# A change to a kernel

A Trainium2 kernel in Tile. Each change is traced through the code before it is run; then its result is given, and at the end why.

## The inputs

From the reference program:

~~~python
D_MODEL = 1024
BATCH = 1
SEQ = 1024
DEPTH = 2
DEC_BATCH = 1
DEC_SEQ = 1024
PAST_LEN = 128
N_EVEN = (DEPTH + 1) // 2
N_ODD = DEPTH // 2
EPS = 1e-5
D_SSD = D_MODEL
SSD_HEAD_DIM = 64
SSD_HEADS = D_SSD // SSD_HEAD_DIM
SSD_GROUPS = 2
SSD_STATE = 64
SSD_CHUNK = 128
D_CONV = 5
CONV_CH = D_SSD + 2 * SSD_GROUPS * SSD_STATE
D_ATT = D_MODEL
DA_HEAD_DIM = 64
DA_HEADS = D_ATT // (2 * DA_HEAD_DIM)
Q_BLOCK = 128
N_BUCKETS = 32
MAX_DISTANCE = 128
IN_AB = D_SSD + CONV_CH + 2 * SSD_HEADS + 4 * D_ATT
D_AB = D_SSD + D_ATT
D_S5 = D_MODEL
S5_GROUP = 16
S5_GROUPS = D_S5 // S5_GROUP
S5_STATE = 64
IN_C = 2 * D_S5
kernel_name = 'hybrid_ssd_diffattn_s5_encoder'
_first_inputs = setup_inputs
_narrow_inputs = setup_inputs
~~~

The reference program's inputs, by name, type and shape:

~~~text
x_prompt: float32 [1, 1024, 1024]
x_sample: float32 [1, 1024, 1024]
norm_w: float32 [2, 1024]
final_norm_w: float32 [1024]
rel_bias: float32 [32, 8]
w_in_ab: float32 [1, 1024, 6432]
conv_w: float32 [1, 5, 1280]
conv_b: float32 [1, 1280]
ssd_dt_bias: float32 [1, 2, 16]
ssd_A_log: float32 [1, 2, 16]
ssd_D: float32 [1, 16]
ssd_norm_w: float32 [1, 1024]
diff_lambda: float32 [1, 4, 64]
diff_subln_w: float32 [1, 128]
w_out_ab: float32 [1, 2048, 1024]
w_in_c: float32 [1, 1024, 2048]
s5_lambda_re: float32 [1, 2, 64, 64]
s5_lambda_im: float32 [1, 2, 64, 64]
s5_log_dt: float32 [1, 2, 64]
s5_B_re: float32 [1, 64, 64, 16]
s5_B_im: float32 [1, 64, 64, 16]
s5_C_re: float32 [1, 2, 64, 16, 64]
s5_C_im: float32 [1, 2, 64, 16, 64]
s5_D: float32 [1, 1024]
w_glu: float32 [1, 1024, 1024]
b_glu: float32 [1, 1024]
w_out_c: float32 [1, 1024, 1024]
~~~

## The kernel

This version passes the check below. Parts that the changes do not touch are left out, as marked.

~~~python
import math
from contextlib import ExitStack, contextmanager
import numpy as np
import concourse.bass as bass
import concourse.bacc as bacc
import concourse.tile as tile
from concourse import mybir
from concourse.bass_utils import run_bass_kernel_spmd
from concourse.masks import make_identity
F32 = mybir.dt.float32
F32R = mybir.dt.float32r
BF16 = mybir.dt.bfloat16
I32 = mybir.dt.int32
AF = mybir.ActivationFunctionType
AL = mybir.AluOpType
AX = mybir.AxisListType
PSUM = bass.MemoryType.PSUM
DRAM = bass.MemoryType.DRAM
S = 1024
D = 1024
NT = 8
H_SSD = 16
H_ATT = 8
EPS = 1e-5
VPRIO = 1000000
EVD, EVS = 5, 7
SLATE = 400
EB, ACOMB = 4, 2
HFAST = True
WB, WR = 18, 4
TOPL = 2048
Z0, X0, DT0, Q0, K0, V0, G0 = 0, 1024, 2304, 2336, 3360, 4384, 5408
BUCKET_EDGES = (8, 12, 16, 23, 32, 46, 64, 91)
def bucket_onehot():
    rel = np.arange(-1023, 1024)
    n = np.abs(rel)
    b = np.where(n < 8, n, 7 + sum((n >= e).astype(np.int64) for e in BUCKET_EDGES))
    b = b + np.where(rel > 0, 16, 0)
    oh = np.zeros((32, TOPL), np.float32)
    oh[b, np.arange(2047)] = 1.0
    return oh
class Kern:
    def __init__(self, ctx, tc, ins, outs):
        self.ctx, self.tc, self.nc = ctx, tc, tc.nc
        self.i = ins
        self.outs = outs
        self.n = 0
        self.queue = []
        self.dram = ctx.enter_context(tc.tile_pool(name="dram", bufs=1, space=DRAM))
        self.const = ctx.enter_context(tc.tile_pool(name="const", bufs=1))
        self.wp = ctx.enter_context(tc.tile_pool(name="wp", bufs=1))
        self.ap_ = ctx.enter_context(tc.tile_pool(name="actp", bufs=1))
        self.io = ctx.enter_context(tc.tile_pool(name="io", bufs=1))
        self.ps = ctx.enter_context(tc.tile_pool(name="ps", bufs=1, space=PSUM))
    def nm(self, p):
        self.n += 1
        return f"{p}_{self.n}"
    def dt_(self, shape, name, dt=F32):
        return self.dram.tile(shape, dt, tag=name, name=name)
    def ct(self, shape, name, dt=F32):
        return self.const.tile(shape, dt, tag=name, name=name)
    def psq(self):
        return self.ps.tile([128, 512], F32, tag="q", name=self.nm("q"), bufs=3)
    def psv(self):
        return self.ps.tile([128, 512], F32, tag="pv", name=self.nm("pv"), bufs=1)
    def pst(self):
        return self.ps.tile([128, 512], F32, tag="tr", name=self.nm("tr"), bufs=2)
    def psd(self):
        t = self.cur["ps"]
        return self.ps.tile([128, 512], F32, tag=t, name=self.nm(t), bufs=2)
    def hot(self):
        return self.tc.high_priority(offset=0)
    @contextmanager
    def stream(self, vec, pool=None, bufs=0):
        old = getattr(self, "cur", None)
        self.cur = dict(ps="tr" if vec else "dn", px="v" if vec else "p", ev=(pool, bufs))
        if vec:
            with self.tc.high_priority(offset=VPRIO):
                yield
        else:
            yield
        self.cur = old
    def dma(self, out, in_):
        self.nc.sync.dma_start(out=out, in_=in_)
    def mm(self, out, l, r, start, stop):
        self.nc.tensor.matmul(out, lhsT=l, rhs=r, start=start, stop=stop)
    def tt(self, out, a, b, op, eng=None):
        (eng or self.nc.vector).tensor_tensor(out=out, in0=a, in1=b, op=op)
    def stt(self, out, a, sc, b, op0, op1):
        self.nc.vector.scalar_tensor_tensor(out=out, in0=a, scalar=sc, in1=b, op0=op0, op1=op1)
    def ts(self, out, a, s1, op0, s2=None, op1=None):
        if op1 is None:
            self.nc.vector.tensor_scalar(out=out, in0=a, scalar1=s1, scalar2=None, op0=op0)
        else:
            self.nc.vector.tensor_scalar(out=out, in0=a, scalar1=s1, scalar2=s2, op0=op0, op1=op1)
    def act(self, out, in_, func=AF.Copy, **kw):
        self.nc.scalar.activation(out=out, in_=in_, func=func, **kw)
    def tp(self, out, in_, n=128):
        self.nc.tensor.transpose(out, in_, self.ident[:n, :n])
    C4 = dict(ab=2, E=3, G=2, x=2, y=4)
    def c4(self, sp, tag, shape=(128, 1024)):
        n = int(np.prod(shape[1:]))
        t = sp.tile([128, 1028 if tag == "ab" else 1024], F32, tag=tag, name=self.nm(tag), bufs=self.C4[tag])
        t = t[:shape[0], :n]
        if len(shape) == 3:
            t = t.rearrange("p (a b) -> p a b", b=shape[2])
        return t
    def rsqrt(self, pool, src, n, mul, add, extra=None, tag="rs", fast=False):
        nc = self.nc
        tag = self.cur["px"] + tag
        x = pool.tile([128, n], F32, tag=tag + "x", name=self.nm("rsx"), bufs=2)
        i_ = pool.tile([128, n], I32, tag=tag + "i", name=self.nm("rsi"), bufs=2)
        y = pool.tile([128, n], F32, tag=tag + "y", name=self.nm("rsy"), bufs=2)
        u = pool.tile([128, n], F32, tag=tag + "u", name=self.nm("rsu"), bufs=2)
# ... lines 115 to 129 left out
        for _ in range(3):
# ... lines 131 to 137 left out
    def setup(self):
# ... lines 139 to 141 left out
        def mask(name, cm, pat, base):
            t = self.ct([128, 128], name)
            nc.gpsimd.affine_select(out=t, in_=self.ones, pattern=[[pat, 128]], channel_multiplier=cm,
                                    base=base, compare_op=AL.is_ge, fill=0.0)
            return t
# ... lines 147 to 174 left out
        with self.tc.tile_pool(name="lam", bufs=1) as p:
            lq = p.tile([128, 4, 64], F32, tag="lq", name="lq")
            self.dma(lq, i["diff_lambda"].rearrange("o a b -> o (a b)").to_broadcast([128, 256]))
            pr = p.tile([128, 2, 64], F32, tag="pr", name="lpr")
            self.tt(pr, lq[:, 0::2, :], lq[:, 1::2, :], AL.mult)
            sm = p.tile([128, 2], F32, tag="sm", name="lsm")
# ... lines 181 to 185 left out
    def setup_bias(self, pool):
        nc = self.nc
        oh = pool.tile([32, TOPL], F32, tag="oh", name="oh")
        self.dma(oh, self.i["onehot"])
        rb = pool.tile([32, 8], F32, tag="rb", name="rb")
        self.dma(rb, self.i["rel_bias"])
        bh = pool.tile([8, TOPL], F32, tag="bh", name="bh")
# ... lines 193 to 203 left out
    def tick(self):
        if self.queue:
            self.queue.pop(0)()
    def load_w(self, w, c0, k0=0):
        hi, lo = [], []
        for k in range(8):
            raw = self.wp.tile([128, 512], F32, tag="raw", name=self.nm("raw"), bufs=WR)
            self.dma(raw, w[k0 + k * 128:k0 + k * 128 + 128, c0:c0 + 512])
            h = self.wp.tile([128, 512], F32R, tag="whl", name=self.nm("wh"), bufs=WB)
            l = self.wp.tile([128, 512], F32R, tag="whl", name=self.nm("wl"), bufs=WB)
            self.act(h, raw)
            self.tt(l, raw, h.bitcast(F32), AL.subtract, self.nc.gpsimd)
            hi.append(h)
            lo.append(l)
        return hi, lo
    def slots(self):
        return [[None, None], [None, None]]
    def slot(self):
        return tuple(self.ap_.tile([128, 4, 512], F32R, tag="act", name=self.nm("ac"), bufs=8)
                     for _ in range(2))
    def load_half(self, sl, th, hf):
        for kq in range(2):
            a = self.slot()
            for n, part in enumerate(a):
                self.dma(part.bitcast(F32), th[n, hf][4 * kq:4 * kq + 4].rearrange("k p t -> p k t"))
            sl[kq][hf] = a
    def load_slots(self, th):
        sl = self.slots()
        for hf in range(2):
            self.load_half(sl, th, hf)
        return sl
    def store_T(self, th, t, kq, hl):
        c = slice((t % 4) * 128, (t % 4) * 128 + 128)
        for n in range(2):
            self.dma(th[n, t // 4][4 * kq:4 * kq + 4, :, c].rearrange("k p t -> p k t"), hl[n].bitcast(F32))
    def store_split(self, src, th, t, kq, scale=1.0, wcol=None):
        hl = [self.ev(F32R).rearrange("p (k t) -> p k t", t=128) for _ in range(2)]
        self.tr_split2(src, hl[0], hl[1], slice(0, 128), scale, wcol, self.psv)
        self.store_T(th, t, kq, hl)
    def mm_fm(self, out, sl, w, cb, hf):
        hi, lo = w
        c = slice(cb * 128, cb * 128 + 128)
        for k in range(8):
            ah, al = sl[k // 4][hf]
            wh, wl = hi[k][:, c], lo[k][:, c]
            self.mm(out, wh, ah[:, k % 4, :], k == 0, False)
            self.mm(out, wh, al[:, k % 4, :], False, False)
            self.mm(out, wl, ah[:, k % 4, :], False, k == 7)
    def mm_tm(self, out, sl, w, t):
        hi, lo = w
        c = slice((t % 4) * 128, (t % 4) * 128 + 128)
        for k in range(8):
            ah, al = sl[k // 4][t // 4]
            wh, wl = hi[k], lo[k]
            self.mm(out, ah[:, k % 4, c], wh, k == 0, False)
            self.mm(out, ah[:, k % 4, c], wl, False, False)
            self.mm(out, al[:, k % 4, c], wh, False, k == 7)
    def tr_split(self, src, kq, hi, lo, cols):
        p = self.pst().rearrange("p (k t) -> p k t", t=128)
        for k in range(4):
            self.tp(p[:, k, :], src[:, (kq * 4 + k) * 128:(kq * 4 + k) * 128 + 128])
        self.split(p, hi[:, :, cols], lo[:, :, cols])
    def split(self, p, hi, lo, scale=1.0):
        self.act(hi, p, AF.Copy, scale=scale)
        if scale == 1.0:
            self.tt(lo, p, hi.bitcast(F32), AL.subtract)
        else:
            self.stt(lo, p, scale, hi.bitcast(F32), AL.mult, AL.subtract)
    def sumsq(self, x, acc, j=None):
        if j is None:
            j = self.io.tile([128, x.free_size()], BF16, tag=self.cur["px"] + "junk", name=self.nm("junk"), bufs=1)
        self.act(j, x, AF.Square, accum_out=acc)
    def small(self, n, tag="sm"):
        return self.io.tile([128, n], F32, tag=self.cur["px"] + tag, name=self.nm(tag), bufs=4)
    def tr_split2(self, src, hi, lo, cols, scale=1.0, wcol=None, ps=None):
        p = (ps or self.psd)().rearrange("p (k t) -> p k t", t=128)
        for k in range(4):
            self.tp(p[:, k, :], src[:, k * 128:k * 128 + 128])
        if wcol is None:
            self.split(p, hi[:, :, cols], lo[:, :, cols], scale)
        else:
            q = src.rearrange("p (k t) -> p k t", t=128)
            self.tt(q, p, wcol.unsqueeze(2).to_broadcast([128, 4, 128]), AL.mult)
            self.act(hi[:, :, cols], q)
            self.tt(lo[:, :, cols], q, hi[:, :, cols].bitcast(F32), AL.subtract, self.nc.gpsimd)
    def norm_first(self, sl, x, nw, p):
        wb = p.tile([128, 1024], F32, tag="wb", name="wb", bufs=1)
        self.dma(wb, nw.unsqueeze(0).to_broadcast([128, 1024]))
        jk = p.tile([128, 1024], BF16, tag="jk", name="jk", bufs=1)
        for hf in range(2):
            a = [self.slot(), self.slot()]
            sl[0][hf], sl[1][hf] = a
            xt = p.tile([128, 4, 1024], F32, tag="xt", name=self.nm("xt"), bufs=2)
            ss = p.tile([128, 4], F32, tag="ss", name=self.nm("ss"), bufs=2)
# ... lines 298 to 302 left out
            for t in range(4):
                for kq in range(2):
# ... lines 305 to 310 left out
                    self.split(q, a[kq][0][:, :, o], a[kq][1][:, :, o])
    def norm_rows(self, sl, rows, nw, r, ps=None):
        x = {}
        def load(t):
            x[t] = [self.ev(), self.ev()]
            for kq in range(2):
                self.dma(x[t][kq], rows(t)[:, kq * 512:kq * 512 + 512])
        def one(t):
            hf, c = t // 4, slice((t % 4) * 128, (t % 4) * 128 + 128)
            if t % 4 == 0:
                sl[0][hf], sl[1][hf] = self.slot(), self.slot()
            for kq in range(2):
                self.ts(x[t][kq], x[t][kq], r(t), AL.mult)
                self.tr_split2(x[t][kq], sl[kq][hf][0], sl[kq][hf][1], c, wcol=nw[:, 4 * kq:4 * kq + 4], ps=ps)
        def first(t):
            with self.tc.high_priority(offset=VPRIO):
                if t == 0:
                    load(t)
                if t < 7:
                    load(t + 1)
                one(t)
        return [lambda t=t: first(t) for t in range(8)]
    def ev(self, dt=F32):
        pool, bufs = self.cur["ev"]
        return pool.tile([128, 512], dt, tag="ev", name=self.nm("ev"), bufs=bufs)
    def silu2(self, p, out):
        th = self.ev()
        self.act(th, p, AF.Tanh, scale=0.5)
        self.stt(out, th, 1.0, p, AL.add, AL.mult)
# ... lines 340 to 362 left out
        x1 = self.dt_([1024, 1024], f"x1{s}")
# ... lines 364 to 385 left out
    def conv(self, s, d, sp, x):
        dtT = x["dtT"] = self.c4(sp, "y", (32, 1024))
        self.dma(dtT, d["xr", 10][0:32])
        for b in (8, 9, 0, 1, 2, 3, 4, 5, 6, 7):
# ... lines 390 to 401 left out
            else:
                n = "BT" if b == 8 else "CT"
                o = x[n] = sp.tile([128, 1024], F32, tag=n, name=self.nm(n), bufs=1)
                oT = x["B"] = sp.tile([128, 8, 128], F32, tag="Bt", name=self.nm("Bt"), bufs=1) if b == 8 else x["B"]
# ... lines 406 to 416 left out
    def proj_qk(self, s, sl, d):
        w = self.i["w_in_ab"][0]
        for which, c0 in (("q", Q0), ("k", K0)):
            for blk in range(2):
                ww = self.load_w(w, c0 + blk * 512)
                for cb in range(4):
                    h = blk * 4 + cb
                    for hf in range(2):
# ... lines 425 to 432 left out
                        yield 5.2
    def proj_tm(self, s, sl, d, which, c0, nxt=None):
        w = self.i["w_in_ab"][0]
        for nb in range(2):
# ... lines 437 to 457 left out
    def ssd_dt(self, x, d, sp):
        nc = self.nc
        SH = (128, 2, 8, 16)
        def t(n, shape=SH):
            return sp.tile(list(shape), F32, tag="dt_" + n, name=self.nm(n), bufs=1)
# ... lines 463 to 469 left out
        for dr in range(2):
# ... lines 471 to 476 left out
        self.act(ef, ef, AF.Exp, scale=-1.0)
# ... lines 478 to 488 left out
        for dr in range(2):
# ... lines 490 to 492 left out
        def sums(lf, lb):
            p = self.pst()
            for dr, l in ((0, lf), (1, lb)):
                self.mm(p[:, dr * 128:dr * 128 + 128], l, a[:, dr].rearrange("p c h -> p (c h)"), True, True)
            return p[:, 0:256]
# ... lines 498 to 502 left out
        for dr in range(2):
            self.tp(p[:, dr * 128:dr * 128 + 128], acs[:, dr].rearrange("p c h -> p (c h)"))
        self.act(aT[:, 0:256], p[:, 0:256])
        for dr in range(2):
# ... lines 507 to 511 left out
        pv = p.rearrange("p (d c h) -> p d c h", d=2, h=16)
        for dr in range(2):
# ... lines 514 to 517 left out
    def load_x(self, d, c, sp):
        xc = self.c4(sp, "x", (128, 16, 64))
        self.dma(xc.rearrange("p h e -> p (h e)"), d["xs"][c].rearrange("p b e -> p (b e)"))
        return xc
    def ssd_state(self, x, xc, c, dr, sp):
        xw = self.c4(sp, "y", (128, 16, 64))
        self.tt(xw, xc, x["w"][:, dr, c].unsqueeze(2).to_broadcast([128, 16, 64]), AL.mult)
        p = self.pst()
        for g in range(2):
            self.mm(p[64 * g:64 * g + 64, :], x["B"][:, c, 64 * g:64 * g + 64],
                    xw[:, 8 * g:8 * g + 8, :], True, True)
        return p
    def ssd(self, s, x, d, sp):
# ... lines 531 to 533 left out
        for c in range(7, 0, -1):
# ... lines 535 to 537 left out
            Hn = sp.tile([128, 8, 64], F32, tag="Hf", name=self.nm("Hb"), bufs=2)
# ... lines 539 to 548 left out
        for c in range(8):
            xc = self.load_x(d, c, sp)
            ct = slice(c * 128, c * 128 + 128)
            M = []
            for g in range(2):
                hs = slice(8 * g, 8 * g + 8)
                gr = slice(64 * g, 64 * g + 64)
                AB = []
# ... lines 557 to 561 left out
                E = AB[1]
# ... lines 563 to 569 left out
                P = sp.tile([128, 2, 128], F32, tag="P", name=self.nm("P"), bufs=1)
                self.tt(P[:, 0, :], cb[:, 0:128], self.UI, AL.mult)
                self.tt(P[:, 1, :], cb[:, 0:128], self.LI, AL.mult)
                G = []
# ... lines 574 to 586 left out
            if c < 7:
                Hbc = sp.tile([128, 8, 64], F32, tag="Hbl", name=self.nm("Hbl"), bufs=1)
# ... lines 589 to 611 left out
            if c < 7:
                p = self.ssd_state(x, xc, c, 0, sp)
                pv = p.rearrange("p (h e) -> p h e", e=64)
                Hn = sp.tile([128, 8, 64], F32, tag="Hf", name=self.nm("Hf"), bufs=2)
# ... lines 616 to 629 left out
    def ssd_out(self, ys, c, yf, zt, sp):
# ... lines 631 to 634 left out
        for kq in range(2):
            hl = [sp.tile([128, 4, 128], F32R, tag="yhl", name=self.nm("yhl"), bufs=2) for _ in range(2)]
# ... lines 637 to 645 left out
    def head(self, s, h, d, hp):
# ... lines 647 to 649 left out
        for m in (1, 0):
            Kt[m] = hp.tile([128, 1024], F32R, tag="K", name=self.nm("K"), bufs=3)
# ... lines 652 to 655 left out
        V = {}
        for n in ("vh", "vl"):
            for q in range(2):
                v = hp.tile([128, 4, 128], F32R, tag="V", name=self.nm("V"), bufs=4)
                self.dma(v.bitcast(F32), d[n, nb][q * 4:q * 4 + 4, :, hc].rearrange("k p e -> p k e"))
                V[n, q] = v
        s0 = hp.tile([128, 8], F32, tag="s0", name=self.nm("s0"), bufs=2)
        for half in range(2):
            oall = hp.tile([128, 4, 128], F32, tag="oall", name=self.nm("oall"), bufs=2)
            ssq = hp.tile([128, 4], F32, tag="ssq", name=self.nm("ssq"), bufs=2)
            gt = hp.tile([128, 4, 128], F32, tag="gt", name=self.nm("gt"), bufs=2)
            w0 = 512 if half == 0 else 0
            Tb = hp.tile([128, 1408], F32, tag=f"Tb{half}", name=self.nm("Tb"), bufs=1)
            self.dma(Tb, bass.AP(tensor=tk.tensor, offset=tk.offset + 127 + w0, ap=[[TOPL - 1, 128], [1, 1408]]))
            self.dma(gt, d["g", nb][half * 4:half * 4 + 4, :, hc].rearrange("k p e -> p k e"))
            for blk in range(2):
                b = half * 2 + blk
                qc = slice(b * 256, b * 256 + 256)
                Q = []
                for m in range(2):
                    q = hp.tile([128, 256], F32R, tag=f"Q{m}", name=self.nm("Q"), bufs=2)
# ... lines 677 to 680 left out
                Ql = hp.tile([64, 2, 256], F32R, tag="Ql", name=self.nm("Ql"), bufs=2)
                self.dma(Ql.bitcast(F32), d["q", h][1, :, qc].rearrange("(m p) t -> p m t", m=2))
                wT = {}
                for q in range(2):
                    for n in ("h", "l"):
                        wT[n, q] = hp.tile([128, 4, 256], F32R, tag="wT", name=self.nm("wT"), bufs=4)
                for t2 in range(2):
                    t = b * 2 + t2
                    cq = slice(t2 * 128, t2 * 128 + 128)
                    E = []
                    st = hp.tile([128, 8], F32, tag="st", name=self.nm("st"), bufs=4)
                    for m in (1, 0):
                        e = hp.tile([128, 1024], F32, tag="e", name=self.nm("e"), bufs=EB)
# ... lines 694 to 727 left out
                oT = hp.tile([128, 256], F32, tag="oT", name=self.nm("oT"), bufs=1)
# ... lines 729 to 739 left out
    def head_out(self, ya, h, half, oall, ssq, s0, gt, hp):
        s2 = hp.tile([128, 4], F32, tag="s2", name=self.nm("s2"), bufs=2)
# ... lines 742 to 747 left out
        py = self.psv()
        for t4 in range(4):
# ... lines 750 to 754 left out
    def flush(self):
        if self.pending is not None:
            next(self.pending, None)
    def out0(self, s, d, part, x, sl1=None):
        sl = self.load_slots(d[("ys", "ya")[part]])
        if part == 1:
            ss = self.io.tile([128, 2, 8], F32, tag="oss", name=self.nm("oss"), bufs=2)
# ... lines 762 to 788 left out
    def s5_setup(self, p):
        nc, i = self.nc, self.i
        def t(n, shape, dt=F32, bufs=1):
            return p.tile(list(shape), dt, tag="m_" + n, name=self.nm(n), bufs=bufs)
        def by_pair(src_ps, dst):
            for gp in range(2):
                for dr in range(2):
                    nc.vector.tensor_copy(
                        out=dst[64 * gp:64 * gp + 64, dr, :].rearrange("p (a b) -> p a b", a=2),
                        in_=src_ps[:, dr * 64:dr * 64 + 64].rearrange("p (a g b) -> p a g b", a=2, g=2)[:, :, gp, :])
# ... lines 799 to 810 left out
        for gp in range(2):
# ... lines 812 to 815 left out
        def v():
            k[0] += 1
            return t(f"v{k[0]}", (128, 2, 32))
        mag, th, r, n = v(), v(), v(), v()
# ... lines 820 to 822 left out
        MG = 12582912.0
# ... lines 824 to 832 left out
        q2, sn, cs = v(), v(), v()
        self.tt(q2, r, r, AL.mult)
        def poly(out, co):
            self.ts(out, q2, co[0], AL.mult)
            for c in co[1:]:
                self.stt(out, out, c, q2, AL.add, AL.mult)
# ... lines 839 to 842 left out
        for _ in range(2):
# ... lines 844 to 848 left out
        pw = [t("pwr", (128, 2, 32, 9)), t("pwi", (128, 2, 32, 9))]
        nc.gpsimd.memset(pw[0][:, :, :, 0], 1.0)
        nc.gpsimd.memset(pw[1][:, :, :, 0], 0.0)
        ar, ai = pw[0][:, :, :, 1], pw[1][:, :, :, 1]
        self.tt(ar, mag, cs, AL.mult)
        self.tt(ai, mag, sn, AL.mult)
        t1, t2 = v(), v()
        for e in range(2, 9):
            br, bi = pw[0][:, :, :, e - 1], pw[1][:, :, :, e - 1]
            self.tt(t1, br, ar, AL.mult)
            self.tt(t2, bi, ai, AL.mult)
            self.tt(pw[0][:, :, :, e], t1, t2, AL.subtract)
            self.tt(t1, br, ai, AL.mult)
            self.tt(t2, bi, ar, AL.mult)
            self.tt(pw[1][:, :, :, e], t1, t2, AL.add)
        self.a8 = self.ct([128, 2, 2, 2, 16, 2], "a8")
        for dr in range(2):
            for a in range(2):
                pr = slice(16 * a, 16 * a + 16)
                for x in range(2):
                    nc.vector.tensor_copy(out=self.a8[:, a, 0, x, :, dr], in_=pw[0][:, dr, pr, 8])
                nc.vector.tensor_copy(out=self.a8[:, a, 1, 0, :, dr], in_=pw[1][:, dr, pr, 8])
                self.ts(self.a8[:, a, 1, 1, :, dr], pw[1][:, dr, pr, 8], -1.0, AL.mult)
# ... lines 872 to 874 left out
        self.tt(den, den, t1, AL.add)
        nc.vector.reciprocal(out=den, in_=den)
        self.ts(nr, ar, -1.0, AL.add)
        self.tt(t1, nr, lr, AL.mult)
        self.tt(t2, ai, li, AL.mult)
        self.tt(cr, t1, t2, AL.add)
        self.tt(cr, cr, den, AL.mult)
        self.tt(t1, ai, lr, AL.mult)
        self.tt(t2, nr, li, AL.mult)
        self.tt(ci, t1, t2, AL.subtract)
        self.tt(ci, ci, den, AL.mult)
# ... lines 886 to 909 left out
        tb = t("tb", (128, 32, 16))
        for dr in range(2):
# ... lines 912 to 934 left out
        self.MIN = [self.dt_([128, 2, 4, 128], f"MIN{k_}") for k_ in range(16)]
        self.MOUT = [self.dt_([128, 4, 4, 128], f"MOUT{k_}") for k_ in range(8)]
        NP = 4
        for q in range(32 // NP):
# ... lines 939 to 941 left out
                def pwk(x, lo, n, rev):
                    ap = pw[x][:, dr, pr, lo:lo + n]
                    if rev:
                        ap = ap[:, :, ::-1]
                    return ap.unsqueeze(3).to_broadcast([128, NP, n, 16])
# ... lines 947 to 985 left out
            for qq in range(NP // 2):
# ... lines 987 to 998 left out
                if qi % 8 == 0:
                    KA = t("KA", (128, 8, 240), bufs=2)
                KS = KA[:, qi % 8]
# ... lines 1002 to 1010 left out
        self.T = [self.dt_([16, 128, 2, 128], f"T{a}") for a in range(2)]
# ... lines 1012 to 1017 left out
    def proj_1(self, s, d, sl):
        for blk in range(4):
            ww = self.load_w(self.i["w_in_c"][0], blk * 512)
            for t in range(8):
                p = self.psd()
                self.mm_tm(p, sl, ww, t)
                o = self.ev()
                rows = slice(t * 128, t * 128 + 128)
                with self.hot():
                    if blk < 2:
# ... lines 1028 to 1030 left out
                if blk < 2:
                    self.dma(d["u", blk][rows], o)
                else:
                    self.dma(d["zc", blk - 2][rows], o)
                self.tick()
    def s5_in(self, s, a, d, sp):
        u = sp.tile([128, 32, 8, 16], F32, tag="u", name=self.nm("u"), bufs=1)
        for t in range(8):
            r = self.ev()
            self.dma(r, d["u", a].rearrange("(c t) f -> t c f", t=8)[t])
            self.nc.vector.tensor_copy(out=u[:, :, t, :], in_=r.rearrange("p (g c) -> p g c", c=16))
        U = u.rearrange("p g t c -> p g (t c)")
        for q in range(8):
            p = self.pst()
            for k in range(4):
                self.tp(p[:, k * 128:k * 128 + 128], U[:, 4 * q + k, :])
            self.act(U[:, 4 * q:4 * q + 4, :].rearrange("p g x -> p (g x)"), p)
            yield 0.5
        return U
    def s5_state(self, s, a, U, sp):
        nc = self.nc
        X = sp.tile([128, 2, 16, 2, 129], F32, tag="X", name=self.nm("X"), bufs=1)
        nc.gpsimd.memset(X[:, :, :, 0, 0], 0.0)
        nc.gpsimd.memset(X[:, :, :, 1, 128], 0.0)
        for gi in range(16):
            if gi % 2 == 0:
                m2 = sp.tile([128, 2, 4, 128], F32, tag="mio", name=self.nm("mi"), bufs=3)
                self.dma(m2, self.MIN[8 * a + gi // 2])
            mi = m2[:, gi % 2]
            p = self.psq().rearrange("p (x c) -> p x c", c=128)
            for gp in range(2):
                for x in range(4):
                    self.mm(p[64 * gp:64 * gp + 64, x, :], mi[:, x, 64 * gp:64 * gp + 64], U[:, 16 * gp + gi, :],
                            True, True)
            for dr in range(2):
                self.act(X[:, :, gi, dr, (1 - dr):(1 - dr) + 128], p[:, 2 * dr:2 * dr + 2, :])
            yield 1.0
        tb = sp.tile([128, 2, 2, 32], F32, tag="tb", name=self.nm("tb"), bufs=1)
        tv = tb.rearrange("p y x (g d) -> p y (x g) d", d=2)
        Xv = X.rearrange("p x g d c -> p (x g) (d c)")
        av = self.a8[:, a].rearrange("p y x g d -> p y (x g) d")
        def at(c):
            return Xv[:, :, c + 1:129 + 127 - c + 1:129 + 126 - 2 * c]
        for c in range(1, 127):
            old, new = at(c - 1), at(c)
            self.tt(tv, old.unsqueeze(1).to_broadcast([128, 2, 32, 2]), av, AL.mult)
            self.tt(new, new, tv[:, 0], AL.add)
            new = new.rearrange("p (x g) d -> p x g d", x=2)
            self.tt(new, new, tb[:, 1, ::-1, :].rearrange("p x (g d) -> p x g d", d=2), AL.add)
            if c % 4 == 3:
                yield 3.0
        return X
    def s5_out(self, s, a, U, X, d, sp):
        hrow = d["h"][a].rearrange("(c t) f -> c t f", t=8)
        for q in range(2):
            hb = {}
            for q4 in range(2):
                ps = [self.psq(), self.psq()]
                for k in range(4):
                    gi = q * 8 + q4 * 4 + k
                    if k % 2 == 0:
                        mo = sp.tile([128, 2, 4, 128], F32, tag="mio", name=self.nm("mo"), bufs=3)
                        self.dma(mo, self.MOUT[4 * a + gi // 4][:, gi % 4:gi % 4 + 2])
                        tm = sp.tile([128, 2, 2, 128], F32, tag="tm", name=self.nm("tm"), bufs=2)
                        self.dma(tm, self.T[a][gi:gi + 2].rearrange("g k b c -> k g b c"))
                    for gp in range(2):
                        rr = slice(64 * gp, 64 * gp + 64)
                        o = ps[gp].rearrange("p (t g c) -> p g t c", t=8, c=16)[:, k]
                        self.mm(o, U[:, 16 * gp + gi, :], tm[:, k % 2, gp, :], True, False)
                        for dr in range(2):
                            for ri in range(2):
                                self.mm(o, X[rr, ri, gi, dr, dr:dr + 128], mo[rr, k % 2, 2 * dr + ri, :], False,
                                        dr == 1 and ri == 1)
                for gp in range(2):
                    p = ps[gp]
                    w, h = self.ev(), self.ev()
                    self.act(w, p, AF.Square)
                    self.ts(w, w, 0.044715, AL.mult, 1.0, AL.add)
                    self.tt(w, w, p, AL.mult)
                    self.act(w, w, AF.Tanh, scale=math.sqrt(2.0 / math.pi))
                    self.stt(h, w, 1.0, p, AL.add, AL.mult)
                    hb[gp, q4] = h = h.rearrange("p (t x) -> p t x", t=8)
                    f0 = gp * 256 + q * 128 + q4 * 64
                    self.dma(hrow[:, :, f0:f0 + 64], h)
                yield 4.3
            for gp in range(2):
                kf = a * 4 + gp * 2 + q
                for hf in range(2):
                    p = self.pst()
                    for t4 in range(4):
                        for q4 in range(2):
                            self.mm(p[64 * q4:64 * q4 + 64, t4 * 128:t4 * 128 + 128], hb[gp, q4][:, hf * 4 + t4, :],
                                    self.ident, True, True)
                    hl = [self.ev(F32R), self.ev(F32R)]
                    self.split(p, hl[0], hl[1], 0.5)
                    for n in range(2):
                        self.dma(d["hg"][n, hf][kf], hl[n].bitcast(F32))
            yield 1.0
    def glu(self, s, d, big=None):
        sl = self.load_slots(d["hg"])
        ex = big or self.cur["ev"][0]
        ld = lambda: (ex.tile([128, 512], F32, tag="ld", name=self.nm("ld"), bufs=6) if big else self.ev())
        sy = None
        if big:
            sy = [[tuple(big.tile([128, 4, 512], F32R, tag="yc", name=self.nm("yc"), bufs=8) for _ in range(2))
                   for _ in range(2)] for _ in range(2)]
        late = []
        def store(y, t, nb):
            if big:
                c = slice((t % 4) * 128, (t % 4) * 128 + 128)
                self.tr_split2(y, sy[nb][t // 4][0], sy[nb][t // 4][1], c, 0.125, ps=self.psv)
            else:
                self.store_split(y, d["yc"], t, nb, 0.125)
        for nb in range(2):
            bg = ld()
            self.dma(bg, self.i["b_glu"][0:1, nb * 512:nb * 512 + 512].to_broadcast([128, 512]))
            ww = self.load_w(self.i["w_glu"][0], nb * 512)
            hrow = d["h"][nb].rearrange("(c t) f -> t c f", t=8)
            zrow = d["zc", nb].rearrange("(c t) f -> t c f", t=8)
            for t in range(8):
                h2, zc = ld(), ld()
                self.dma(h2, hrow[t])
                self.dma(zc, zrow[t])
                self.tt(h2, h2, zc, AL.mult, self.nc.gpsimd)
                p = self.psd()
                self.mm_tm(p, sl, ww, t)
                if late:
                    store(*late.pop())
                y = zc
                self.tt(y, p, bg, AL.add)
                self.act(y, y, AF.Tanh, scale=0.5)
                self.stt(y, y, 1.0, h2, AL.add, AL.mult)
                late.append((y, t, nb))
        store(*late.pop())
        return sy
    def out1(self, s, d, out, sl=None):
        sl = sl or self.load_slots(d["yc"])
        rows = d["x1"].rearrange("(c t) f -> t c f", t=8)
        orow = out.rearrange("(c t) f -> t c f", t=8)
        ss = self.io.tile([128, 8, 2], F32, tag="fss", name=self.nm("fss"), bufs=2)
# ... lines 1171 to 1197 left out
    @staticmethod
    def result(g):
        while True:
            try:
                next(g)
            except StopIteration as e:
                return e.value
    @staticmethod
    def drain(g):
        for _ in g:
            pass
    def run(self):
# ... lines 1210 to 1212 left out
        def work(name, side="left"):
            return tc.tile_pool(name=name, bufs=1, side=side, reuse_waits="tile")
        def D0(s, sl, nxt=None):
            self.proj_fm(s, sl, d[s])
            for which, c0 in (("z", Z0), ("qk", 0), ("v", V0), ("g", G0)):
                if which == "qk":
                    self.drain(self.proj_qk(s, sl, d[s]))
                else:
                    self.proj_tm(s, sl, d[s], which, c0, nxt if which == "g" else None)
            self.queue += nxt or []
        @contextmanager
        def P(bufs, pool):
            with self.stream(False, pool, bufs):
                yield
        def V(name, f, bufs=0):
            with self.stream(True), work(name) as sp:
                self.cur["ev"] = (sp, bufs)
                f(sp)
        def ST(sp):
            self.setup_bias(sp)
        def MS(sp):
            self.drain(self.s5_setup(sp))
        def SS(s):
            def f(sp):
                x = {}
                self.drain(self.conv(s, d[s], sp, x))
                self.ssd_dt(x, d[s], sp)
                self.drain(self.ssd(s, x, d[s], sp))
            return f
        def HH(s):
            def f(sp):
                self.pending = None
                for h in range(8):
                    self.drain(self.head(s, h, d[s], sp))
                self.flush()
                self.flush()
            return f
        def S5(s):
            def f(sp):
                for a in range(2):
                    g = self.s5_in(s, a, d[s], sp)
                    U = self.result(g)
                    X = self.result(self.s5_state(s, a, U, sp))
                    self.drain(self.s5_out(s, a, U, X, d[s], sp))
            return f
        rx = self.ct([128, 8], "rx")
        def NR(sp):
            ss = sp.tile([128, 8], F32, tag="ss", name="ss1", bufs=1)
            for t in range(8):
                xt = sp.tile([128, 1024], F32, tag="x", name=self.nm("xt"), bufs=3)
                jk = sp.tile([128, 1024], BF16, tag="jk", name=self.nm("jk"), bufs=1)
                self.dma(xt, xs[1][t * 128:t * 128 + 128, :])
                self.sumsq(xt, ss[:, t:t + 1], jk)
            self.nc.vector.tensor_copy(out=rx, in_=self.rsqrt(sp, ss, 8, 1.0 / D, EPS, fast=True))
        def NF(sp):
            self.norm_first(sl0, xs[0], self.i["norm_w"][0], sp)
        sl0, sl1, h0, h1 = (self.slots() for _ in range(4))
        self.ident = self.ct([128, 128], "ident")
        make_identity(self.nc, self.ident)
        V("nf", NF)
        with tc.high_priority(offset=-SLATE):
            self.setup()
        V("nr", NR)
        with work("evd", "right") as ep:
            with P(EVD, ep):
                D0(0, sl0, self.norm_rows(sl1, lambda t: xs[1][t * 128:t * 128 + 128, :], self.nw[:, 0, :],
                                           lambda t: rx[:, t:t + 1]))
            V("bias", ST)
            V("msetup", MS)
            V("ssd0", SS(0))
# ... lines 1283 to 1303 left out
def build(nc, names_shapes, out_shapes):
    ins = {n: nc.dram_tensor(f"in_{n}_dram", sh, F32, kind="ExternalInput").ap() for n, sh in names_shapes}
    outs = [nc.dram_tensor(f"out_{i}_dram", sh, F32, kind="ExternalOutput").ap()
            for i, sh in enumerate(out_shapes)]
    with tile.TileContext(nc, schedule_with_timeline_sim=True) as tc:
        with ExitStack() as ctx:
            k = Kern(ctx, tc, ins, [o[0] for o in outs])
            k.run()
    return k
def kernel(**inputs):
    nc = bacc.Bacc("TRN2", target_bir_lowering=False, num_devices=1)
    arrays = {n: np.ascontiguousarray(a) for n, a in inputs.items()}
    arrays["onehot"] = bucket_onehot()
    build(nc, [(n, a.shape) for n, a in arrays.items()], [(1, S, D), (1, S, D)])
    nc.finalize()
    r = run_bass_kernel_spmd(nc, [{f"in_{n}_dram": a for n, a in arrays.items()}], core_ids=[0])
    return r.results[0]["out_0_dram"], r.results[0]["out_1_dram"]
~~~

## The check

Each version is built for the chip and then run in the instruction-level simulator with its race detector on. The run must end, and the outputs must be finite and agree with the reference within bounds. A version can fail by a data race, a semaphore race, a deadlock, NaN or inf, wrong values, a read of memory that it has not written, or a refusal by the build. The simulator fills memory that was never written with NaN and refuses most reads of bytes that still belong to an earlier tile. Tile gives a tile its slot at its first write; tiles of one tag take their slots in the order in which the code first writes them, while other ready work may be reordered; a deadlock over slots is found when the kernel is built. The race detector takes semaphore waits and drains, with what follows from them, as order. Queue order serves between TensorE's matmuls and transposes, except in the row-tile case below; on another engine it does not order a compute instruction's write after an earlier compute instruction's read, whatever the distance. It also counts as data races, when nothing orders them, two engines on one PSUM bank and 32-partition quadrant, reads included; two matmuls from different row tiles of one tiling mode into one bank and quadrant; and two Pool instructions in which different Q7 cores both read or both write the same 16 partitions, the cores being counted from each operand's start partition. A wait on an engine's compute instruction covers its earlier compute instructions. Most reads of SBUF or PSUM bytes last written under another tensor's name are refused, padding included.

## Change 1, to the kernel above

~~~diff
--- before.py
+++ after.py
@@ -29,6 +29,9 @@
 HFAST = True
 WB, WR = 18, 4
 TOPL = 2048
+TENG = (0, 1)
+SENG = (0, 1, 1, 0, 0)
+MB, TB, BB, HB, XB, INK = 3, 3, 3, 3, 3, 4
 Z0, X0, DT0, Q0, K0, V0, G0 = 0, 1024, 2304, 2336, 3360, 4384, 5408
 BUCKET_EDGES = (8, 12, 16, 23, 32, 46, 64, 91)
 def bucket_onehot():
@@ -861,14 +864,17 @@
             self.tt(t1, br, ai, AL.mult)
             self.tt(t2, bi, ar, AL.mult)
             self.tt(pw[1][:, :, :, e], t1, t2, AL.add)
-        self.a8 = self.ct([128, 2, 2, 2, 16, 2], "a8")
-        for dr in range(2):
-            for a in range(2):
-                pr = slice(16 * a, 16 * a + 16)
-                for x in range(2):
-                    nc.vector.tensor_copy(out=self.a8[:, a, 0, x, :, dr], in_=pw[0][:, dr, pr, 8])
-                nc.vector.tensor_copy(out=self.a8[:, a, 1, 0, :, dr], in_=pw[1][:, dr, pr, 8])
-                self.ts(self.a8[:, a, 1, 1, :, dr], pw[1][:, dr, pr, 8], -1.0, AL.mult)
+        self.r8 = self.ct([128, 2, 32], "r8")
+        self.tt(self.r8, mag, mag, AL.mult)
+        for _ in range(2):
+            self.tt(self.r8, self.r8, self.r8, AL.mult)
+        self.w8 = [self.ct([128, 2, 32], f"w8{x}") for x in range(2)]
+        c8, s8 = self.w8
+        for k_ in range(3):
+            self.tt(t2, sn, cs, AL.mult)
+            self.tt(cs, sn, sn, AL.mult)
+            self.ts(c8 if k_ == 2 else cs, cs, -2.0, AL.mult, 1.0, AL.add)
+            self.ts(s8 if k_ == 2 else sn, t2, 2.0, AL.mult)
         den, nr, cr, ci = v(), v(), v(), v()
         self.tt(den, lr, lr, AL.mult)
         self.tt(t1, li, li, AL.mult)
@@ -1033,99 +1039,151 @@
                 else:
                     self.dma(d["zc", blk - 2][rows], o)
                 self.tick()
-    def s5_in(self, s, a, d, sp):
-        u = sp.tile([128, 32, 8, 16], F32, tag="u", name=self.nm("u"), bufs=1)
+    def s5_turns(self, p):
+        self.TAB = self.dt_([128, 32, 2, 2, 128], "TAB")
+        for dr in range(2):
+            for a in range(4):
+                pr = slice(8 * a, 8 * a + 8)
+                eng = TENG[dr] and self.nc.gpsimd or self.nc.vector
+                tab = p.tile([128, 2, 8, 128], F32, tag=f"tab{dr}", name=self.nm("tab"), bufs=2)
+                tmp = p.tile([128, 2, 8, 64], F32, tag=f"tmp{dr}", name=self.nm("tmp"), bufs=1)
+                T = tab if dr == 0 else tab[:, :, :, ::-1]
+                for x in range(2):
+                    self.act(T[:, x, :, 0], self.w8[x][:, dr, pr])
+                n = 1
+                while n < 128:
+                    wr, wi = (T[:, x, :, n - 1].unsqueeze(2).to_broadcast([128, 8, n]) for x in range(2))
+                    br, bi = T[:, 0, :, 0:n], T[:, 1, :, 0:n]
+                    u, v = tmp[:, 0, :, 0:n], tmp[:, 1, :, 0:n]
+                    orr, oi = T[:, 0, :, n:2 * n], T[:, 1, :, n:2 * n]
+                    self.tt(u, bi, wi, AL.mult, eng)
+                    self.tt(orr, br, wr, AL.mult, eng)
+                    self.tt(orr, orr, u, AL.subtract, eng)
+                    self.tt(v, bi, wr, AL.mult, eng)
+                    self.tt(oi, br, wi, AL.mult, eng)
+                    self.tt(oi, oi, v, AL.add, eng)
+                    n *= 2
+                for x in range(2):
+                    self.dma(self.TAB[:, pr, x, dr, :], tab[:, x])
+    def s5_in(self, a, q, d, sp):
+        u = sp.tile([128, 16, 8, 16], F32, tag="u", name=self.nm("u"), bufs=2)
+        rows = d["u", a].rearrange("(c t) (g f) -> t c g f", t=8, g=2)
         for t in range(8):
-            r = self.ev()
-            self.dma(r, d["u", a].rearrange("(c t) f -> t c f", t=8)[t])
-            self.nc.vector.tensor_copy(out=u[:, :, t, :], in_=r.rearrange("p (g c) -> p g c", c=16))
+            r = self.ev()[:, 0:256]
+            self.dma(r.rearrange("p (g f) -> p g f", g=2), rows[t][:, :, q * 128:q * 128 + 128])
+            self.tt_copy(u[:, :, t, :], r.rearrange("p (g c) -> p g c", c=16))
         U = u.rearrange("p g t c -> p g (t c)")
-        for q in range(8):
+        for x in range(4):
             p = self.pst()
             for k in range(4):
-                self.tp(p[:, k * 128:k * 128 + 128], U[:, 4 * q + k, :])
-            self.act(U[:, 4 * q:4 * q + 4, :].rearrange("p g x -> p (g x)"), p)
-            yield 0.5
+                self.tp(p[:, k * 128:k * 128 + 128], U[:, 4 * x + k, :])
+            self.act(U[:, 4 * x:4 * x + 4, :].rearrange("p g x -> p (g x)"), p)
         return U
-    def s5_state(self, s, a, U, sp):
+    def tt_copy(self, o, i):
+        self.nc.gpsimd.tensor_copy(out=o, in_=i)
+    def s5_pair(self, pg, k, U, sp):
         nc = self.nc
-        X = sp.tile([128, 2, 16, 2, 129], F32, tag="X", name=self.nm("X"), bufs=1)
-        nc.gpsimd.memset(X[:, :, :, 0, 0], 0.0)
-        nc.gpsimd.memset(X[:, :, :, 1, 128], 0.0)
-        for gi in range(16):
-            if gi % 2 == 0:
-                m2 = sp.tile([128, 2, 4, 128], F32, tag="mio", name=self.nm("mi"), bufs=3)
-                self.dma(m2, self.MIN[8 * a + gi // 2])
-            mi = m2[:, gi % 2]
-            p = self.psq().rearrange("p (x c) -> p x c", c=128)
+        mi = sp.tile([128, 4, 128], F32, tag="mi", name=self.nm("mi"), bufs=MB)
+        self.dma(mi, self.MIN[pg // 2][:, pg % 2])
+        tab = sp.tile([128, 2, 2, 128], F32, tag="tab", name=self.nm("tab"), bufs=TB)
+        self.dma(tab, self.TAB[:, pg])
+        p = self.pst()
+        for gp in range(2):
+            for x in range(4):
+                self.mm(p[64 * gp:64 * gp + 64, x * 128:x * 128 + 128], mi[:, x, 64 * gp:64 * gp + 64],
+                        U[:, 8 * gp + k, :], True, True)
+        b = sp.tile([128, 2, 2, 128], F32, tag="b", name=self.nm("b"), bufs=BB)
+        m = sp.tile([128, 2, 2, 128], F32, tag="m", name=self.nm("m"), bufs=BB)
+        cs, sn = (tab[:, x].unsqueeze(2).to_broadcast([128, 2, 2, 128]) for x in range(2))
+        G, E = nc.gpsimd, SENG
+        e = lambda i: G if E[i] else None
+        if E[0]:
+            self.act(b.rearrange("p d r c -> p (d r c)"), p)
+            pv = b
+        else:
+            pv = p.rearrange("p (d r c) -> p d r c", d=2, r=2)
+        self.tt(m, pv, sn, AL.mult, e(0))
+        self.tt(b, pv, cs, AL.mult, e(0))
+        self.tt(b[:, :, 0], b[:, :, 0], m[:, :, 1], AL.add, e(1))
+        self.tt(b[:, :, 1], b[:, :, 1], m[:, :, 0], AL.subtract, e(1))
+        for dr in range(2):
+            r8 = self.r8[:, dr, pg:pg + 1].to_broadcast([128, 128])
+            for x in range(2):
+                o, i = m[:, dr, x], b[:, dr, x]
+                if dr == 1:
+                    o, i = o[:, ::-1], i[:, ::-1]
+                nc.vector.tensor_tensor_scan(out=o, data0=r8, data1=i, initial=0.0, op0=AL.mult, op1=AL.add)
+        X = self.X[pg % len(self.X)]
+        self.tt(b, m, sn, AL.mult, e(2))
+        self.tt(m, m, cs, AL.mult, e(3))
+        x0, x1 = (X[:, x, 1:257].rearrange("p (d c) -> p d c", d=2) for x in range(2))
+        self.tt(x0, m[:, :, 0], b[:, :, 1], AL.subtract, e(4))
+        self.tt(x1, m[:, :, 1], b[:, :, 0], AL.add, e(4))
+        return X
+    def s5_unit(self, a, q, U, d, sp, between):
+        hq = [sp.tile([128, 8, 128], F32, tag="hq", name=self.nm("hq"), bufs=HB) for _ in range(2)]
+        for k in range(8):
+            gi = q * 8 + k
+            pg = a * 16 + gi
+            X = self.s5_pair(pg, k, U, sp)
+            if k % 2 == 0:
+                ps = self.psq()
+            mo = sp.tile([128, 4, 128], F32, tag="mo", name=self.nm("mo"), bufs=MB)
+            self.dma(mo, self.MOUT[pg // 4][:, pg % 4])
+            tm = sp.tile([128, 2, 128], F32, tag="tm", name=self.nm("tm"), bufs=MB)
+            self.dma(tm, self.T[a][gi])
             for gp in range(2):
-                for x in range(4):
-                    self.mm(p[64 * gp:64 * gp + 64, x, :], mi[:, x, 64 * gp:64 * gp + 64], U[:, 16 * gp + gi, :],
-                            True, True)
-            for dr in range(2):
-                self.act(X[:, :, gi, dr, (1 - dr):(1 - dr) + 128], p[:, 2 * dr:2 * dr + 2, :])
-            yield 1.0
-        tb = sp.tile([128, 2, 2, 32], F32, tag="tb", name=self.nm("tb"), bufs=1)
-        tv = tb.rearrange("p y x (g d) -> p y (x g) d", d=2)
-        Xv = X.rearrange("p x g d c -> p (x g) (d c)")
-        av = self.a8[:, a].rearrange("p y x g d -> p y (x g) d")
-        def at(c):
-            return Xv[:, :, c + 1:129 + 127 - c + 1:129 + 126 - 2 * c]
-        for c in range(1, 127):
-            old, new = at(c - 1), at(c)
-            self.tt(tv, old.unsqueeze(1).to_broadcast([128, 2, 32, 2]), av, AL.mult)
-            self.tt(new, new, tv[:, 0], AL.add)
-            new = new.rearrange("p (x g) d -> p x g d", x=2)
-            self.tt(new, new, tb[:, 1, ::-1, :].rearrange("p x (g d) -> p x g d", d=2), AL.add)
-            if c % 4 == 3:
-                yield 3.0
-        return X
-    def s5_out(self, s, a, U, X, d, sp):
+                rr = slice(64 * gp, 64 * gp + 64)
+                o = ps.rearrange("p (g t k c) -> p g k t c", g=2, t=8, k=2)[:, gp, k % 2]
+                self.mm(o, U[:, 8 * gp + k, :], tm[:, gp, :], True, False)
+                for dr in range(2):
+                    for ri in range(2):
+                        self.mm(o, X[rr, ri, 130 * dr:130 * dr + 128], mo[rr, 2 * dr + ri, :], False,
+                                dr == 1 and ri == 1)
+            if k % 2 == 1:
+                w = self.ev()
+                self.act(w, ps, AF.Square, scale=math.sqrt(0.044715))
+                self.stt(w, w, 1.0, ps, AL.add, AL.mult)
+                self.act(w, w, AF.Tanh, scale=math.sqrt(2.0 / math.pi))
+                for gp in range(2):
+                    c = slice(gp * 256, gp * 256 + 256)
+                    f = slice((k - 1) * 16, (k + 1) * 16)
+                    self.stt(hq[gp][:, :, f],
+                             w[:, c].rearrange("p (t f) -> p t f", t=8), 1.0,
+                             ps[:, c].rearrange("p (t f) -> p t f", t=8), AL.add, AL.mult)
+            for f in between.pop(k, ()):
+                f()
         hrow = d["h"][a].rearrange("(c t) f -> c t f", t=8)
-        for q in range(2):
-            hb = {}
-            for q4 in range(2):
-                ps = [self.psq(), self.psq()]
-                for k in range(4):
-                    gi = q * 8 + q4 * 4 + k
-                    if k % 2 == 0:
-                        mo = sp.tile([128, 2, 4, 128], F32, tag="mio", name=self.nm("mo"), bufs=3)
-                        self.dma(mo, self.MOUT[4 * a + gi // 4][:, gi % 4:gi % 4 + 2])
-                        tm = sp.tile([128, 2, 2, 128], F32, tag="tm", name=self.nm("tm"), bufs=2)
-                        self.dma(tm, self.T[a][gi:gi + 2].rearrange("g k b c -> k g b c"))
-                    for gp in range(2):
-                        rr = slice(64 * gp, 64 * gp + 64)
-                        o = ps[gp].rearrange("p (t g c) -> p g t c", t=8, c=16)[:, k]
-                        self.mm(o, U[:, 16 * gp + gi, :], tm[:, k % 2, gp, :], True, False)
-                        for dr in range(2):
-                            for ri in range(2):
-                                self.mm(o, X[rr, ri, gi, dr, dr:dr + 128], mo[rr, k % 2, 2 * dr + ri, :], False,
-                                        dr == 1 and ri == 1)
-                for gp in range(2):
-                    p = ps[gp]
-                    w, h = self.ev(), self.ev()
-                    self.act(w, p, AF.Square)
-                    self.ts(w, w, 0.044715, AL.mult, 1.0, AL.add)
-                    self.tt(w, w, p, AL.mult)
-                    self.act(w, w, AF.Tanh, scale=math.sqrt(2.0 / math.pi))
-                    self.stt(h, w, 1.0, p, AL.add, AL.mult)
-                    hb[gp, q4] = h = h.rearrange("p (t x) -> p t x", t=8)
-                    f0 = gp * 256 + q * 128 + q4 * 64
-                    self.dma(hrow[:, :, f0:f0 + 64], h)
-                yield 4.3
-            for gp in range(2):
-                kf = a * 4 + gp * 2 + q
-                for hf in range(2):
-                    p = self.pst()
-                    for t4 in range(4):
-                        for q4 in range(2):
-                            self.mm(p[64 * q4:64 * q4 + 64, t4 * 128:t4 * 128 + 128], hb[gp, q4][:, hf * 4 + t4, :],
-                                    self.ident, True, True)
-                    hl = [self.ev(F32R), self.ev(F32R)]
-                    self.split(p, hl[0], hl[1], 0.5)
-                    for n in range(2):
-                        self.dma(d["hg"][n, hf][kf], hl[n].bitcast(F32))
-            yield 1.0
+        for gp in range(2):
+            f0 = gp * 256 + q * 128
+            self.dma(hrow[:, :, f0:f0 + 128], hq[gp])
+        def late(gp, hf):
+            kf = a * 4 + gp * 2 + q
+            p = self.pst()
+            for t4 in range(4):
+                self.tp(p[:, t4 * 128:t4 * 128 + 128], hq[gp][:, hf * 4 + t4, :])
+            hl = [self.ev(F32R), self.ev(F32R)]
+            self.split(p, hl[0], hl[1], 0.5)
+            for n in range(2):
+                self.dma(d["hg"][n, hf][kf], hl[n].bitcast(F32))
+        return [lambda gp=gp, hf=hf: late(gp, hf) for gp in range(2) for hf in range(2)]
+    def s5(self, d, sp):
+        self.X = [sp.tile([128, 2, 258], F32, tag=f"X{x}", name=self.nm("X"), bufs=1) for x in range(XB)]
+        for X in self.X:
+            for x in range(2):
+                self.nc.gpsimd.memset(X[:, :, 257 * x:257 * x + 1], 0.0)
+        U = self.s5_in(0, 0, d, sp)
+        late = []
+        for un in range(4):
+            nxt = []
+            between = {1 + i: [f] for i, f in enumerate(late)}
+            if un < 3:
+                between.setdefault(INK, []).append(lambda: nxt.append(self.s5_in((un + 1) // 2, (un + 1) % 2, d, sp)))
+            late = self.s5_unit(un // 2, un % 2, U, d, sp, between)
+            if nxt:
+                U = nxt[0]
+        for f in late:
+            f()
     def glu(self, s, d, big=None):
         sl = self.load_slots(d["hg"])
         ex = big or self.cur["ev"][0]
@@ -1249,11 +1307,7 @@
             return f
         def S5(s):
             def f(sp):
-                for a in range(2):
-                    g = self.s5_in(s, a, d[s], sp)
-                    U = self.result(g)
-                    X = self.result(self.s5_state(s, a, U, sp))
-                    self.drain(self.s5_out(s, a, U, X, d[s], sp))
+                self.s5(d[s], sp)
             return f
         rx = self.ct([128, 8], "rx")
         def NR(sp):
@@ -1279,6 +1333,7 @@
                                            lambda t: rx[:, t:t + 1]))
             V("bias", ST)
             V("msetup", MS)
+            V("turns", self.s5_turns)
             V("ssd0", SS(0))
             V("head0", HH(0))
             with P(EVD, ep):
~~~

### Trace

1. The diff, hunk by hunk.
- Constants: TENG, SENG, and MB, TB, BB, HB, XB = 3, INK = 4.
- `s5_setup`: `a8` goes. New const tiles `r8` and `w8` [128,2,32]; `cs`, `sn`, `t2` are overwritten.
- `s5_turns`: DRAM `TAB`; tags `tab0/1` (bufs 2), `tmp0/1`; VectorE for dr 0, Pool for dr 1.
- `s5_in`: tag `u` [128,16,8,16], bufs 2; Pool copies; PSUM `tr`.
- `s5_pair`: tags mi, tab, b, m; PSUM `tr`; scans; `X` tiles [128,2,258].
- `s5_unit`: tags hq (bufs 3), mo, tm; PSUM `q`; deferred `late` closures.
- `s5`: X memsets, unit loop with `between`.
- `run`: calls `self.s5`, adds `V("turns", ...)`.

2. Setup. `r8` = mag², squared twice, so mag⁸. Each doubling forms `t2 = sn*cs`, `cs = sn²`, then 1−2sn² and 2·t2; three trips give cos 8θ and sin 8θ in `w8`. `sn` is read before its overwrite in each trip. Printed later lines use `ar`, `ai`, `lr`, `li`. Parts of `s5_setup` are left out, so later use of `cs`/`sn` is not judged.

3. Turns. `T[..,0]` = w. Trip n=1 writes column 1 = w·w; n=2 writes columns 2..3 = T[0:2]·w²; n=64 writes 64..127, with `tmp` width 64 sufficient. So T[j] = w^(j+1), and all 128 columns are written before the DMA. All Pool operands start at partition 0 with 128 partitions, so each core keeps its own 16 partitions. `TAB[:, pr, x, dr, :]` covers every pg, x, dr.

4. Scan algebra. In `s5_pair`, `b0 = b0·cs + b1·sn` and `b1 = b1·cs − b0·sn` is multiplication by conj(T). The scan gives g_c = r8·g_(c−1) + conj(w^(c+1))·b_c. The back rotation `x0 = m0·cs − m1·sn`, `x1 = m1·cs + m0·sn` gives h_c = (r8·w)·h_(c−1) + b_c, the old recurrence. For dr 1 table and scan are both reversed. X layout: forward states at 1..128, backward at 129..256. The read `130*dr:130*dr+128` takes 0..127 (zero, then h_0..h_126) and 130..257 (g_1..g_127, then zero), matching the old shifts. Columns 0 and 257 come from the memsets. With E[0]=0 the PSUM operand goes to VectorE only, one PSUM input per instruction; Pool touches only SBUF `b`, `m`.

5. Index mapping. Old U index 16·gp+gi is feature gp·256+gi·16. New `rows` splits f by g=2, slices q·128, so index 8·gp+k is feature gp·256+(8q+k)·16. These agree. `MIN[pg//2][:, pg%2]` equals `MIN[8a+gi//2]`, and `MOUT[pg//4]` equals `MOUT[4a+gi//4]`.

6. Accumulation groups in `ps`. Groups (k even, gp0), (k even, gp1), (k odd, gp0), (k odd, gp1) each begin with start=True in one bank. The Trainium skill, PSUM — Partial Sum Buffer, states that such a matmul clears the written-bits of the bank but not the data. Each group finishes its five matmuls before the next starts, on disjoint columns, so the sums survive.

7. Do row tiles collide in `ps`? The old code had `ps = [self.psq(), self.psq()]`, one bank per gp. Now a single `ps = self.psq()` serves both. For gp=0, `X[rr,...]` and `mo[rr,...]` start at partition 0 with K=64: row tile 0. For gp=1 they start at partition 64: another row tile of the same 64-row mode. Both write 128 output partitions of the same bank, so all four quadrants. The same skill page says that different row tiles must not access one bank at once and that software has to synchronise them. The check counts this by bank and quadrant, not by bytes. The PE order is: full-K (gp0), four tile-0 matmuls, full-K (gp1), four tile-64 matmuls. The full-K matmul in between is linked only by queue order, and Tile puts no semaphore between these TensorE instructions. Could a wait supply the order? The gp=1 matmuls wait on X (VectorE), `mo` and `tm` (DMA), all already needed by gp=0, and none follows from gp=0's completion. The two row tiles reach one bank unordered, at un=0, k=0, if the program gets built.

8. Slots of `hq` (bufs 3). Unit 0 first writes hq A0, A1 at k=1. Their last readers are `late(gp,hf)`, run in unit 1: `between = {1:(0,0), 2:(0,1), 3:(1,0), 4:(1,1)+s5_in}`. Unit 1 at k=1 writes B0 (third slot), then B1 before `between.pop(1)`. B1 needs A0's slot, freed after the `hrow` DMA and `late(0,0)`, `late(0,1)`. Can those run while the B1 write stalls? `late` needs `tr` tiles and `ev` tiles in code order.
- `tr` order in unit 1: p(k0), p(k1), late00, p(k2), late01. p(k2) is written by matmuls needing only mi, U and a slot. mi rotates with three slots, freed by earlier matmuls. p(k2) is released by the two VectorE multiplies into m, b of k2; with BB=3 these need the slots of unit 0's k7, already free. late01 needs only a slot from late00 or p(k2).
- `ev` order: w(k1), hl, hl (late00), hl, hl (late01), w(k3). w(k1) stays held by the stalled B1 write. late00's pair frees after its DMAs, so three ev slots suffice: w, plus a pair where `lo` reads `hi`. The ev depth for S5 is set in the left-out part of `run`; the old code kept four `h` tiles plus two `hl` live, so at least six existed.
The scheduler may place late00 and late01 ahead of the B1 write, so the slot frees and no cycle forms. Units 2 and 3 repeat this with the rotation shifted: C0 needs A1's slot, long free; C1 needs B0's, freed by late01.

9. Slots of `u` (bufs 2). At un=0, k=4, U1 takes the second slot. At un=1, k=4, U2 needs U0's, whose readers ended in unit 0. X tiles are fixed, pg % 3, and Tile orders their rewrite after the matmul reads. `q` (bufs 3): ps(k0,1) is held until the B1 write, and ps(k2,3), ps(k4,5) have slots.

10. Space in KiB per partition. Old: u 16, X about 33, mio 12, tm 4. New: u 16, X 6, mi 6, tab 6, b 6, m 6, mo 6, tm 3, hq 12, total 67 against about 65. Turns pool: 32 + 8 = 40. The kernel total cannot be formed from printed lines.

11. Other PSUM access. `ps` is read by ScalarE Square, then VectorE, chained through `w`. In `s5_pair` the two halves `p[64*gp:...]` are column tiles with full K, in different quadrants. `late` transposes have full K. The [128, 8 steps of 32, 16] matmul output stays within one bank.

12. Weighing. Values, indices and slots close. The remaining fault is step 7: merging both gp groups into one bank puts matmuls from row tiles 0 and 64 into the same bank and quadrants with only queue order between them. Lesser risks are a build refusal (space, the broadcast or reversed scan operands) or the intervening full-K matmul being counted as order. The forecast is a data race on the `q` bank in `s5_unit`.

Verdict before the run: it fails with a data race (chance of passing: 22 in 100).

### Result

The version failed with a data race.

~~~text
PsumBankConflict: PSUM bank conflict (core 0): PE WRITE(q_5504_27615) and the earlier PE WRITE(q_5504_27615) both use PSUM bank 0, partitions 0-31, and nothing orders them: the earlier instruction is PE instruction #11138 and engine PE is only synchronized with PE instructions through #11113. PSUM collision: two Tensor Engine matmuls from different row tiles (stationary operands at SBUF partitions 0 and 64, tiling mode 64x128) write the same PSUM bank quadrant (partitions 0-127 and 0-127) without ordering. The PE array runs different row tiles of one tiling mode concurrently; on trn2 this is NRT error 1004 (PSUM_COLLISION) at 4 or more fp32 columns per matmul and silently wrong sums at 1-2 columns.
Prior Instruction I-27624 :  PE Matmult out=[dt.float32@q_5504_27615_set:[[512, 128], [32, 8], [1, 16]]] in=[dt.float32@mo_5505_27616_set+384:[[512, 64], [1, 128]], dt.float32@X_5481_27528_set+388:[[516, 64], [1, 128]]] start_tensor_calc=False stop_tensor_calc=True tile_size=(64, 128) tile_position=(0, 0) 
Current Instruction I-27626 :  PE Matmult out=[dt.float32@q_5504_27615_set+256:[[512, 128], [32, 8], [1, 16]]] in=[dt.float32@mo_5505_27616_set+32768:[[512, 64], [1, 128]], dt.float32@X_5481_27528_set+33024:[[516, 64], [1, 128]]] start_tensor_calc=False stop_tensor_calc=False tile_size=(64, 128) tile_position=(64, 0) 
~~~

## Trying a fix

Step 7 found it: I-27624 is the gp=0 group's last matmul (position 0), I-27626 the gp=1 group's first X matmul (position 64), at columns 0 and 256 of one `q_5504_27615`. Each gp needs its own bank; four values of `k` fill each.

~~~diff
--- before.py
+++ after.py
@@ -1127,6 +1127,6 @@
             pg = a * 16 + gi
             X = self.s5_pair(pg, k, U, sp)
-            if k % 2 == 0:
-                ps = self.psq()
+            if k % 4 == 0:
+                ps = [self.psq(), self.psq()]
             mo = sp.tile([128, 4, 128], F32, tag="mo", name=self.nm("mo"), bufs=MB)
             self.dma(mo, self.MOUT[pg // 4][:, pg % 4])
@@ -1135,5 +1135,5 @@
             for gp in range(2):
                 rr = slice(64 * gp, 64 * gp + 64)
-                o = ps.rearrange("p (g t k c) -> p g k t c", g=2, t=8, k=2)[:, gp, k % 2]
+                o = ps[gp].rearrange("p (t g c) -> p g t c", t=8, c=16)[:, k % 4]
                 self.mm(o, U[:, 8 * gp + k, :], tm[:, gp, :], True, False)
                 for dr in range(2):
@@ -1141,15 +1141,14 @@
                         self.mm(o, X[rr, ri, 130 * dr:130 * dr + 128], mo[rr, 2 * dr + ri, :], False,
                                 dr == 1 and ri == 1)
-            if k % 2 == 1:
-                w = self.ev()
-                self.act(w, ps, AF.Square, scale=math.sqrt(0.044715))
-                self.stt(w, w, 1.0, ps, AL.add, AL.mult)
-                self.act(w, w, AF.Tanh, scale=math.sqrt(2.0 / math.pi))
+            if k % 4 == 3:
+                f = slice((k - 3) * 16, (k + 1) * 16)
                 for gp in range(2):
-                    c = slice(gp * 256, gp * 256 + 256)
-                    f = slice((k - 1) * 16, (k + 1) * 16)
+                    w = self.ev()
+                    self.act(w, ps[gp], AF.Square, scale=math.sqrt(0.044715))
+                    self.stt(w, w, 1.0, ps[gp], AL.add, AL.mult)
+                    self.act(w, w, AF.Tanh, scale=math.sqrt(2.0 / math.pi))
                     self.stt(hq[gp][:, :, f],
-                             w[:, c].rearrange("p (t f) -> p t f", t=8), 1.0,
-                             ps[:, c].rearrange("p (t f) -> p t f", t=8), AL.add, AL.mult)
+                             w.rearrange("p (t f) -> p t f", t=8), 1.0,
+                             ps[gp].rearrange("p (t f) -> p t f", t=8), AL.add, AL.mult)
             for f in between.pop(k, ()):
                 f()
~~~

Row tiles 0 and 64 now write separate live tiles, hence separate banks; a reused `q` slot waits for its readers, which waited for the matmuls. Two of three `q` slots are held for four values of `k`, and nothing in `s5_pair` takes that tag. The first `hq` write moves to `k` = 3, after both closures that free its slot. No SBUF is added. A value fault or race hidden later in the run is the remaining risk. Chance of passing: 80 in 100.

The patched version passed the check.

The run confirms that separate banks close the race and that the new `q` rotation builds; the patched version was not run on a chip. It cures the fault. Only the merge of both `gp` into one bank is given up, with two `q` slots now held over four values of `k`. The printed lines show no other place where row tiles share a bank.

## Why change 1 failed

The rule that decides is in the Trainium skill, PSUM — Partial Sum Buffer: different row tiles must not access one bank at once, and software has to order them. Before the change, `ps = [self.psq(), self.psq()]` gave each `gp` its own bank.

The message puts error 1004 at 4 or more fp32 columns per matmul, and these write 8·16 = 128, so a chip can meet the fault unless the intervening full-K matmul prevents the overlap, which was not tried.

The trace in hindsight. Step 7 decided it. Steps 4 and 8 hold where they take the first two multiplies to be VectorE's, since `SENG[0]` is 0. The totals 67 and 40 KiB of step 10 recount. Two details are inexact: in step 4 Pool also reads `tab`, as `sn` under `e(2)`, which is in SBUF too, and in step 10 the old `X` is 33,024 bytes, 32.25 KiB rather than about 33.

The result settles two doubts of step 12: the build accepted the kernel, and the full-K matmul was not counted as order. The pass of the patched version supports steps 2 to 5 in the simulator only. It does not test the `hq` stall of step 8, because `hq` is now first written at `k` 3, after `late(0,0)` and `late(0,1)`; that no slot cycle forms is borne out by the failing version, which was built and reached the simulator. Step 8's `ev` depth was inferred from old code, since `run` is partly left out.

To carry over. When several matmuls write one PSUM bank and 32-partition quadrant, list the start partition and K of each one's operands and its number of output partitions; operands at partitions 0 and 64 with K=64 and 128 output partitions are different row tiles of one tiling mode (64x128), and neither disjoint columns nor queue order separates them. Give each row tile its own bank, or order them by a wait.
